# A change to a kernel

A Trainium2 kernel in raw Bass for eight cores. Each change is traced through the code before it is run; then its result is given, and at the end why.

## The inputs

From the reference program:

~~~python
D_MODEL = 1024
BATCH = 2
SEQ = 16384
DEPTH = 4
DEC_BATCH = 8
DEC_SEQ = 32
PAST_LEN = 4096
CHUNK = 64
D_MIX = D_MODEL
D_A = D_MIX // 2
N_A_HEADS = 4
A_HEAD_DIM = D_A // N_A_HEADS
GMLP_CHUNK = 128
D_B = D_MIX // 4
POOL_WINDOWS = (2, 4, 8, 16)
N_POOL_GROUPS = len(POOL_WINDOWS)
POOL_GROUP = D_B // N_POOL_GROUPS
POOL_HIST = max(POOL_WINDOWS) - 1
D_C = D_MIX - D_A - D_B
CONV_W = 3
CONV_HIST = CONV_W - 1
D_IN = 2 * D_A + D_B + 3 * D_C
D_FF = 11 * D_MODEL // 4
EPS = 1e-6
kernel_name = 'hybrid_stream_gmlp_pool_shortconv'
def setup_inputs(seed: int = 0) -> dict:
    key = jax.random.key(seed)
    ks = jax.random.split(key, 24)
    f32 = jnp.float32
    nrm = lambda k, s, sc: jax.random.normal(k, s, f32) * sc
    return {
        'x_prompt': nrm(ks[0], (BATCH, SEQ, D_MODEL), 1.0),
        'x_sample': nrm(ks[1], (DEC_BATCH, DEC_SEQ, D_MODEL), 1.0),
        'state_pool': nrm(ks[2], (DEPTH, DEC_BATCH, POOL_HIST, D_B), 1.0),
        'state_conv': nrm(ks[3], (DEPTH, DEC_BATCH, CONV_HIST, D_C), 1.0),
        'state_ffn_conv': nrm(ks[4], (DEPTH, DEC_BATCH, CONV_HIST, 2 * D_FF), 1.0),
        'norm1_g': 1.0 + nrm(ks[5], (DEPTH, D_MODEL), 0.02),
        'w_in': nrm(ks[6], (DEPTH, D_MODEL, D_IN), D_MODEL ** -0.5),
        'w_s': nrm(ks[7], (DEPTH, N_A_HEADS, GMLP_CHUNK, GMLP_CHUNK), 0.5 * GMLP_CHUNK ** -0.5),
        'b_s': 1.0 + nrm(ks[8], (DEPTH, N_A_HEADS, GMLP_CHUNK), 0.1),
        'w_pool': nrm(ks[9], (DEPTH, N_POOL_GROUPS, POOL_GROUP, POOL_GROUP), POOL_GROUP ** -0.5),
        'pool_scale': 1.0 + nrm(ks[10], (DEPTH, D_B), 0.1),
        'w_conv': nrm(ks[11], (DEPTH, CONV_W, D_C), CONV_W ** -0.5),
        'w_out': nrm(ks[12], (DEPTH, D_MIX, D_MODEL), D_MIX ** -0.5),
        'norm2_g': 1.0 + nrm(ks[13], (DEPTH, D_MODEL), 0.02),
        'w_up': nrm(ks[14], (DEPTH, D_MODEL, 2 * D_FF), D_MODEL ** -0.5),
        'w_fconv': nrm(ks[15], (DEPTH, CONV_W, 2 * D_FF), CONV_W ** -0.5),
        'b_fconv': nrm(ks[16], (DEPTH, 2 * D_FF), 0.02),
        'w_down': nrm(ks[17], (DEPTH, D_FF, D_MODEL), D_FF ** -0.5),
        'final_g': 1.0 + nrm(ks[18], (D_MODEL,), 0.02),
    }
~~~

## The kernel

This version passes the check below. Parts that the changes do not touch are left out, as marked.

~~~python
import numpy as np
import concourse.bass as bass
import concourse.mybir as mybir
from concourse.bass_utils import run_bass_kernel_spmd
F32 = mybir.dt.float32
BF16 = mybir.dt.bfloat16
F16 = mybir.dt.float16
ALU = mybir.AluOpType
AF = mybir.ActivationFunctionType
D = 1024
KC = 8
DEPTH = 4
DFF = 2816
NJ = 22
NCH = 44
# ... lines 16 to 19 left out
HALO = 384
# ... lines 21 to 31 left out
LC = SHIFT + GAP + SAMP
BSW = 128 + LC
# ... lines 34 to 38 left out
O_WF = O_WCV + DEPTH * 2 * 3
O_BF = O_WF + DEPTH * NCH * 3
# ... lines 41 to 46 left out
class Tile:
    def __init__(self, idx, tok0, T, cut, last, out=None):
# ... lines 49 to 62 left out
        self.first = idx == 0
        self.last = last
        self.nreal = T - (GAP + SAMP if last else 0)
        self.px = PX if last else 0
        self.xn = "x%d" % (idx % 2)
    def units(self, start, cut):
# ... lines 69 to 74 left out
def make_tiles():
    ts = [Tile(0, 0, 1024, (576, 640, 704, 704), False, out=(128, 256, 384, 384))]
    for i in range(1, 4):
        ts.append(Tile(i, 1024 + 896 * (i - 1), 896, (448,) * DEPTH, False))
    t0 = 1024 + 896 * 3
    ts.append(Tile(4, t0, NTOK - t0 + GAP + SAMP, (410,) * DEPTH, True))
    return ts
class Count:
    def __init__(self, step=1):
        self.handle, self.step, self.n, self.at, self.was = None, step, 0, {}, {}
    def inc(self, *key):
        self.n += self.step
        self.at[key] = self.n
        return self.handle, self.step
    def also(self, *key):
        self.at[key] = self.n
    def again(self, handle):
        self.handle, self.n, self.was, self.at = handle, 0, self.at, {}
class Queue:
# ... lines 94 to 96 left out
    def wait_ge(self, count, *key):
        if count.handle is None:
            return
        v = count.was[key]
        if self.seen.get(count, 0) < v:
            self.seen[count] = v
            self.e.wait_ge(count.handle, v)
# ... lines 104 to 106 left out
    def matmul(self, *a, **k):
        return self
    def activation(self, *a, **k):
        return self
# ... lines 111 to 122 left out
    def then_inc(self, *a):
        return self
# ... lines 125 to 143 left out
def build():
# ... lines 145 to 160 left out
    bs2_d = din("bs2", [128, DEPTH * BSW])
# ... lines 162 to 181 left out
    bs2 = sb("bs2_b", [128, DEPTH * BSW], BF16)
    wpool = sb("wpool_b", [128, DEPTH * 2, 128], BF16)
    ones_b = sb("ones_b", [128, 128], BF16)
# ... lines 185 to 220 left out
    T = TW
# ... lines 222 to 233 left out
    s_f = [[cv.skip([128, 2, FW], F32) for _ in range(NF)] for _ in range(2)]
# ... lines 235 to 237 left out
    cv.t = sb("union", [128, ub // 4], F32)
    u_b, vt, P, A1, A2, acc, Q, d_b = [cv.view(s) for s in (s_u, s_vt, s_P, s_A1, s_A2, s_acc, s_Q, s_d)]
    hid_t = cv.view(s_hid)
    at = [0]
    u_b, P, A1, A2, acc, Q, d_b, hid, ycat = [Cols(b_, at) for b_ in (u_b, P, A1, A2, acc, Q, d_b, hid_t, ycat_t)]
    fscr = [[cv.view(s) for s in r] for r in s_f]
    nq = [cv.t[:, nqo + i * SQW:nqo + (i + 1) * SQW] for i in range(6)]
    ycf = ycat_t[:].rearrange("p a b -> p (a b)").bitcast(F32)
    TN = max(t.T - t.cut[l] for t in tiles for l in range(DEPTH))
    N3, N4 = 7, 6
    hflat = h[:].rearrange("p a b -> p (a b)").bitcast(BF16)
    yflat = ycat_t[:].rearrange("p a b -> p (a b)")
    f0 = s_f[0][0][0] // 2
    fflat = cv.t[:].bitcast(BF16)[:, f0:z0 // 2]
    assert (NP + N3) * TN <= KC * (2 + TMAX) and (2 * NP - N3) * TN <= z0 // 2 - f0
    yq0 = NP * TN // 2
    assert (yq0 + 2 * YQW) <= KC * TW // 2
    def blocks(flat, at_, k, n):
        return flat[:, at_ * TN:(at_ + k) * TN].rearrange("p (a b) -> p a b", a=k)[:, :, 0:n]
    def sums(name, n):
        if name == "T1":
            return [(a, b_ - a, blocks(yflat, a, b_ - a, n)) for a, b_ in T1_AT.values()]
        if name == "T2":
            return [(0, NP, blocks(hflat, 0, NP, n))]
        if name == "T3":
            return [(0, N3, blocks(hflat, NP, N3, n)), (N3, NP - N3, blocks(fflat, 0, NP - N3, n))]
        return [(0, N4, blocks(fflat, NP - N3, N4, n)), (N4, NP - N4, blocks(fflat, NP - N3 + N4, NP - N4, n))]
    zq = cv.t[:, z0 // 4:z0 // 4 + 2 * YQW]
    yq = [zq[:, i * YQW:(i + 1) * YQW] for i in range(2)] + [ycf[:, yq0 + i * YQW:yq0 + (i + 1) * YQW] for i in range(2)]
    xflat = xbuf[1][:].rearrange("p a b -> p (a b)")
    ioff = [0]
    def ix(n, dt=F32):
        o = ioff[0]
        ioff[0] += n if dt == F32 else (n + 1) // 2
        assert ioff[0] <= KC * T1
        return xflat[:, o:o + n] if dt == F32 else xflat[:, o:ioff[0]].bitcast(BF16)[:, 0:n]
    wsTf = ix(DEPTH * 4 * 128).rearrange("p (a b) -> p a b", a=DEPTH * 4)
    maskt = ix(128)
    wsCf = ix(DEPTH * 4 * LC).rearrange("p (a b) -> p a b", a=DEPTH * 4)
    maskC = ix(LC)
    bsf = ix(DEPTH * BSW)
    bsh = ix(DEPTH * BSW, BF16)
    bsr = ix(DEPTH * BSW)
    sffn = ix(DEPTH * NCH * 2).rearrange("p (a b) -> p a b", b=2)
    ftmp = ix(DEPTH * NCH).rearrange("p (a b) -> p a b", b=1)
    dum = sb("dum", [128, 1], F32)
    accb = sb("accb", [128, 3, SQW], BF16)
# ... lines 285 to 290 stand in the diff
        return xbuf[t.idx % 2]
    def block_id(ti, l, i):
        return BLOCKS * (DEPTH * ti + l) + i
    def block_src(i):
        l, b = i // BLOCKS % DEPTH, i % BLOCKS
        if b < B_V:
            return w_in_d[l, b]
        if b < B_U:
            return w_v_d[l, b - B_V]
        if b < B_G:
            return w_in_d[l, 3 + b - B_U]
        if b == B_G:
            return w_in_d[l, 5]
        if b < B_UP:
            return w_out_d[l, b - B_O]
        if b < B_DN:
            return w_up_d[l, b - B_UP]
        return w_dn_d[l, b - B_DN, :, 0:ring_cols(b)]
    def ring_cols(b):
        if b < B_DN or (b - B_DN) % 3 < 2:
            return SLOT
        return 12 * 128
    def quadrants(ti, l, g, s_):
        pa, pb = SLOT_PAIRS[s_]
        w = ringv(block_id(ti, l, B_DN + 3 * g + s_))
        return [w[:, q * (pb - pa) * 128:(q + 1) * (pb - pa) * 128] for q in range(4)]
    def ringv(i):
        return ring[:, i % NSLOT, 0:ring_cols(i % BLOCKS)]
    def in_range(t, l, gi, s):
        if gi == 0:
            return (t.F[l] if s == 2 else t.Q[l]), t.cin[l]
        return t.cin[l], t.T
    def chunks(t, l):
        return [(a, min(128, t.T - a)) for a in range(t.V[l], t.T, 128)]
    def pieces(q0, q1):
        out = []
        a = q0
        while a < q1:
            cs = a // 128 * 128
            out.append((cs, a, min(cs + 128, q1)))
            a = out[-1][2]
# ... lines 332 to 337 stand in the diff
        m = t.D[l] + (t.T - t.D[l]) // 2
        return [(t.D[l], m), (m, t.T)]
    def ffn_items(t, l):
        out = []
        u = ffn_units(t, l)
        fs = 0
        for j0, j1, us in ((0, NFRONT, (0,)), (0, NFRONT, (1,)), (NFRONT, NJ - NBACK, (2,)),
                           (NJ - NBACK, NJ, (0,)), (NJ - NBACK, NJ, (1,))):
            for j in range(j0, j1):
                w = halves(t, l) if us[0] == 2 else [u[us[0]]]
                out.append((j, us[0], w, fs // 2 % NF, fs % 2))
                fs += len(w)
        return out
    def norm_cols(n):
        ti, l, kind, gi = n
        t = tiles[ti]
        if kind == 2:
            return mix_units(t, l)[gi]
        if l == DEPTH:
            return ffn_units(t, DEPTH - 1)[gi]
        if n[:3] == (0, 0, 1):
            r = t.nranges(0, 0) + t.nranges(0, 1)
            return (r[0], r[2], r[1])[gi]
        (a, e_), = t.nranges(l, gi)
        return a, e_
    def norm_gain(n):
        ti, l, kind, gi = n
        return O_FG if l == DEPTH else (O_G1 if kind == 1 else O_G2) + l * KC
    def order(n):
        if n[2] == 1 and n[1] > 0 and n[3] == 0:
            return [m for m, gi in DN_DONE if gi == 0]
        return list(range(KC))
    summed = {}
    for t in tiles:
        for l in range(DEPTH):
            own = [(t.idx, l, 2, 0), (t.idx, l, 2, 1)]
            if l == DEPTH - 1 and not t.last:
                own += [(t.idx + 1, 0, 1, 0), (t.idx + 1, 0, 1, 1)]
            for n in own + [(t.idx, l + 1, 1, 0), (t.idx, l + 1, 1, 1)]:
                summed[n] = len(summed) % 3
    def s_by(S, g):
        return g_s if S == "S1" and g < 2 else v_s
    def after(t, l):
        return t.idx, l + 1, 1
    def left_over(t, l):
        if l:
# ... lines 384 to 390 stand in the diff
    x_in = [Count(16) for _ in range(4)]
    x_act, x_low, cst_in, wp_in, misc_out, v_out = [Count(16) for _ in range(6)]
# ... lines 393 to 399 stand in the diff
    for nm, cs in (("ring", ring_in), ("xin", x_in), ("ini", ini), ("yout", y_out)):
        for i, c_ in enumerate(cs):
            counts["%s%d" % (nm, i)] = c_
    def pe_program(pe):
# ... lines 404 to 412 stand in the diff
            ps_use[key] = b
            return b
        def weights(i):
            pe.wait_ge(ring_in[i % NSLOT], i)
            return ringv(i)
        def norm_sum(n):
            c0, c1 = norm_cols(n)
            b = bank(("sum",) + n, (a_rs,) + n)
            pe.wait_ge(v_init, "ones")
            if n[:3] == (0, 0, 1):
                src = hid_t if n[3] == 0 else ycat_t
                off = norm_cols((0, 0, 1, 1))[1] - norm_cols((0, 0, 1, 1))[0] if n[3] == 2 else 0
                for k in range(KC):
                    pe.wait_ge(*((v_sq,) if n[3] == 0 and k % 2 else (a_sq,)), *n, k)
                    ins = pe.e.matmul(ps[:, b, 0:c1 - c0], ones_b[:], src[:, k, off:off + c1 - c0], start=k == 0, stop=k == KC - 1)
            else:
                pe.wait_ge(*((g_sq,) if n[1:3] == (0, 1) else (v_sq,)), *n, "sum")
                ins = pe.e.matmul(ps[:, b, 0:c1 - c0], ones_b[:], accb[:, summed[n], 0:c1 - c0], start=True, stop=True)
            ins.then_inc(*s_sum.inc(*n))
        def features(i, j, t, l, c0, c1, key, freed, done, gi, first=False):
            wv = weights(i).rearrange("p (t k m) -> p t k m", t=2, k=KC)
            b = bank(key, freed)
            n = (t.idx, l, 1, gi)
            for k in range(KC):
                pe.wait_ge(v_h, *n, k if first and not (t.last and gi) else "all")
                ins = pe.e.matmul(ps[:, b, 0:c1 - c0], wv[:, j, k, :], h[:, k, 2 + c0:2 + c1], start=k == 0, stop=k == KC - 1)
            ins.then_inc(*done)
        def v_chunk(t, l, c_):
            t0, L = c_
            i = block_id(t.idx, l, B_V)
            w0 = weights(i).rearrange("p (k m) -> p k m", k=4)
            w1 = weights(i + 1).rearrange("p (k m) -> p k m", k=4)
            key = (t.idx, l, "v", t0 // 128)
            b = bank(key, (a_in,) + key)
            if t.idx == 0 and l == 0 and t0 < 96:
                pe.wait_ge(v_h, 0, 0, 1, 2, "all")
            pe.wait_ge(v_h, t.idx, l, 1, 0, "all")
            if t0 + L > t.cin[l]:
                pe.wait_ge(v_h, t.idx, l, 1, 1, "all")
            for k in range(KC):
                ins = pe.e.matmul(ps[0:L, b, :], h[:, k, 2 + t0:2 + t0 + L], (w0, w1)[k // 4][:, k % 4, :], start=k == 0, stop=k == KC - 1)
            ins.then_inc(*s_in.inc(*key))
        def mixer(t, l):
            ti = t.idx
            T = t.T
            for gi in range(2):
                if gi == 1:
                    for c_ in chunks(t, l):
                        if c_[0] + c_[1] <= t.cin[l]:
                            v_chunk(t, l, c_)
                for x_, (s, j) in enumerate(IN_ORDER):
                    if gi == 0 and x_ == 2:
                        for n in left_over(t, l):
                            norm_sum(n)
                    if gi == 0 and x_ == 5 and not left_over(t, l):
                        norm_sum((0, 0, 1, 2))
                        norm_sum((0, 0, 1, 1))
                    c0, c1 = in_range(t, l, gi, s)
                    key = (ti, l, gi, s, j)
                    freed = (v_q, ti, l, gi, j) if s == 1 else (a_in,) + key
                    features(block_id(ti, l, s), j, t, l, c0, c1, key, freed, s_in.inc(*key), gi, x_ == 0)
            for c_ in chunks(t, l):
# ... lines 475 to 489 stand in the diff
                    i = 0
                    while i < len(pcs):
                        cs, a, e_ = pcs[i]
                        if cs + 128 > T:
                            pe.e.matmul(ps[:, b, a - q0:e_ - q0], ones_b[r0:r0 + 2, :], bs2[r0:r0 + 2, o_ + 128:o_ + 128 + LC],
                                        start=first_m, stop=False)
                            i += 1
                        elif a > cs or e_ < cs + 128:
                            pe.e.matmul(ps[:, b, a - q0:e_ - q0], ones_b[r0:r0 + 2, :], bs2[r0:r0 + 2, o_ + a - cs:o_ + e_ - cs],
                                        start=first_m, stop=False)
                            i += 1
                        else:
                            j_ = i
                            while j_ < len(pcs) and pcs[j_][0] + 128 <= min(T, q1):
                                j_ += 1
                            nchk = j_ - i
                            rhs = bs2[r0:r0 + 2, o_:o_ + 128]
                            bo = ps[:, b, a - q0:a - q0 + 128 * nchk]
                            if nchk > 1:
                                rhs = rhs.rearrange("p (c q) -> p c q", c=1).broadcast_to([2, nchk, 128])
                                bo = bo.rearrange("p (c q) -> p c q", c=nchk)
                            pe.e.matmul(bo, ones_b[r0:r0 + 2, :], rhs, start=first_m, stop=False)
                            i = j_
# ... lines 513 to 518 stand in the diff
                        if cs + 128 > T:
                            L, wm = T - cs, wsC
# ... lines 521 to 527 stand in the diff
                             s_mix.inc(ti, l, gi, 6 + j), 1)
                for j in range(2):
                    b = bank((ti, l, "p", gi, j), (a_mix, ti, l, gi, j))
                    pe.wait_ge(wp_in, "wp")
                    pe.wait_ge(v_d, ti, l, j)
                    pe.e.matmul(ps[:, b, 0:q1 - q0], wpool[:, l * 2 + j, :], d_b[:, j, q0:q1], start=True, stop=True).then_inc(
                        *s_mix.inc(ti, l, gi, 4 + j))
                if gi == 1:
                    norm_sum((ti, l, 2, 0))
                for m in range(KC):
                    wv = weights(block_id(ti, l, B_O + m // 2)).rearrange("p (t k m) -> p t k m", t=2, k=KC)
                    b = bank((ti, l, "o", m, gi), (v_x, ti, l, 2, m, gi))
                    for x_, k in enumerate((0, 1, 2, 3, 6, 7, 4, 5)):
                        if 4 <= k < 6:
                            pe.wait_ge(a_mix, ti, l, gi, k - 4)
                        else:
                            pe.wait_ge(v_mix, ti, l, gi, k)
                        ins = pe.e.matmul(ps[:, b, 0:q1 - q0], wv[:, m % 2, k, :], ycat[:, k, q0:q1], start=x_ == 0, stop=x_ == KC - 1)
                    ins.then_inc(*s_out.inc(ti, l, m, gi))
        def ffn(t, l):
            ti = t.idx
            for x_, (j, u, us, fi, fh) in enumerate(ffn_items(t, l)):
                wv = weights(block_id(ti, l, B_UP + j)).rearrange("p (k t m) -> p k t m", k=KC, t=2)
                n = us[0][1] - us[0][0]
                if u == 2 and turn[0] % 2:
                    turn[0] += 1
                for t_ in range(2):
                    for hf, (a, e_) in enumerate(us):
                        b = bank((ti, l, "up", j, u, t_, hf), (v_up, ti, l, j, u, t_))
                        if not t.first:
                            pe.wait_ge(a_hist, ti, l, "h")
                        for k in range(KC):
                            pe.wait_ge(v_h, ti, l, 2, min(u, 1), k if x_ == 0 and t_ == 0 else "all")
                            ins = pe.e.matmul(ps[:, b, 0:n + 2], wv[:, k, t_, :], h[:, k, a:e_ + 2], start=k == 0, stop=k == KC - 1)
                    ins.then_inc(*s_up.inc(ti, l, j, u, t_))
                if x_ == 0:
                    norm_sum((ti, l, 2, 1))
            units = ffn_units(t, l)
            nu = t.T - t.cut[l]
            ahead = l == DEPTH - 1 and not t.last
            def gate_of(k, gi):
                pe.wait_ge(g_gate, ti, l, k, 2 if NFRONT <= k < NJ - NBACK else gi)
            def product(name, g, pa=0, pb=NP):
                n = nu
                A, S, T_ = {"P1": (0, None, None), "P2": (1, None, None), "P3": (1, "S4", None), "P4": (3, None, "T4"),
                            "P5": (2, "S1", "T1"), "P6": (0, "S2", "T2"), "P7": (2, "S3", "T3")}[name]
                if name == "P3" and g == NG - 1:
                    A = 2
                fresh = name in ("P1", "P2", "P5") and pa == 0
                b_name = "dA" if name in ("P1", "P6", "P7", "P4") else "dB" if name in ("P5", "P3") else "dC"
                key = (ti, l, b_name, g)
                if fresh:
                    freed = {"dA": (v_x, ti, l, 1, 2 * g + 1, 1), "dB": (v_x, ti, l, 1, 2 * g, 0), "dC": (v_x, ti, l, 1, 2 * g, 1)}
                    ps_at[key] = bank(key, freed[b_name])
                b = ps_at[key]
# ... lines 583 to 585 left out
                for p in range(pa, pb):
# ... lines 587 to 592 left out
                    if T_:
                        i_ = [x for x, (a, k, _) in enumerate(sums(T_, n)) if a <= p < a + k][0]
# ... lines 595 to 597 left out
                    else:
                        k, gi = {"P1": (p, 1), "P2": (NP + p, 1), "P3": (NP + p, 0)}[name]
                        gate_of(k, gi)
                        rhs = hid[:, k, units[gi][0]:units[gi][1]]
                    ins = pe.e.matmul(ps[:, b, 0:n], w, rhs, start=fresh and p == 0, stop=p == NP - 1,
                                      skip_group_check=name in before)
# ... lines 604 to 608 left out
            def plain(m, gi):
                b = bank((ti, l, "d", m, gi), (v_x, ti, l, 1, m, gi))
                c0, c1 = units[gi]
                for k in range(NJ):
# ... lines 613 to 615 left out
                    ins = pe.e.matmul(ps[:, b, 0:c1 - c0], w[:, (c % 16) * 128:(c % 16 + 1) * 128], hid[:, k, c0:c1],
# ... lines 617 to 661 left out
    def act_program(act):
        turn = [0]
        holder = {}
        def copy(out, in_, done, func=AF.Copy, **kw):
            return act.e.activation(out=out, in_=in_, func=func, **kw).then_inc(*done)
        def rs(n):
# ... lines 668 to 671 left out
            copy(r, ps[:, ps_use.get(("sum",) + n, 0), 0:c1 - c0], a_rs.inc(*n, "ln"), AF.Ln, bias=C(O_EPS), scale=1.0 / D)
            act.wait_ge(a_rs, *n, "ln")
            copy(r, r, a_rs.inc(*n), AF.Exp, scale=-0.5)
        def square(n, p, src):
# ... lines 676 to 682 left out
            else:
                turn[0] += 1
                slot = 2 + turn[0] % (4 if n[2] == 2 else 2)
            own = (n[2], slot)
            if own in holder:
                act.wait_ge(*holder[own])
            holder[own] = ((g_sq,) + n + (p,)) if 0 < p < KC - 2 else (by,) + n + ("sum",)
            ps_use[("sq",) + n + (p,)] = slot
            act.wait_ge(*src)
            copy(bufs[slot][:, 0:c1 - c0], xap(t)[:, k, c0:c1], a_sq.inc(*n, p), AF.Square)
        def direct(n, buf, off, ks, src):
            c0, c1 = norm_cols(n)
            for k in ks:
                act.wait_ge(*src(k))
                copy(buf[:, k, off:off + c1 - c0], xap(tiles[0])[:, k, c0:c1], a_sq.inc(*n, k), AF.Square)
        def v_chunk(t, l, c_):
            t0, L = c_
            ci = t0 // 128
            key = (t.idx, l, "v", ci)
            b = ps_use.get(key, 0)
            act.wait_ge(s_in, *key)
            if t.last and L < 128:
                copy(vt[0:L, ci, :], ps[0:L, b, :], a_in.inc(*key, "vt"))
                if l:
                    act.wait_ge(v_out, l - 1)
                copy(vf[0:L, :], ps[0:L, b, :], a_in.inc(*key))
            else:
                copy(vt[0:L, ci, :], ps[0:L, b, :], a_in.inc(*key))
        def mixer(t, l):
# ... lines 712 to 717 left out
            else:
                act.wait_ge(v_init, "hist")
                act.wait_ge(s_sum, 0, 0, 1, 0)
            if ti:
                act.wait_ge(a_hist, ti - 1, l, "p")
            copy(P[:, :, F:F + 16], phist[:, l, :, :], a_hist.inc(ti, l, "P"))
            if not t.first:
                copy(h[:, :, 0:2], hhist[:, l, :, :], a_hist.inc(ti, l, "h"))
            for gi in range(2):
# ... lines 727 to 730 left out
                for x_, (s, j) in enumerate(IN_ORDER):
                    if gi == 0 and x_ == 2:
                        for n in left_over(t, l):
                            rs(n)
                        copy(Q[:, :, Q0:Q0 + 2], qhist[:, l, :, :], a_hist.inc(ti, l, "Q"))
                    if gi == 0 and x_ == 3 and not left_over(t, l):
                        direct((0, 0, 1, 2), ycat_t, norm_cols((0, 0, 1, 1))[1] - norm_cols((0, 0, 1, 1))[0], range(KC),
                               lambda k: (x_low, "x"))
                        direct((0, 0, 1, 1), ycat_t, 0, range(KC), lambda k: (x_in[1], 0, 1))
                    if gi == 0 and x_ == 5 and not left_over(t, l):
                        rs((0, 0, 1, 2))
                        rs((0, 0, 1, 1))
                    c0, c1 = in_range(t, l, gi, s)
                    key = (ti, l, gi, s, j)
                    b = ps_use.get(key, 0)
                    if s == 0:
                        act.wait_ge(s_in, *key)
                        copy(acc[:, j, c0:c1], ps[:, b, 0:c1 - c0], a_in.inc(*key))
                    elif s == 2:
                        act.wait_ge(s_in, *key)
                        if t.last and gi == 1:
                            copy(P[:, j, 16 + c0:16 + s0], ps[:, b, 0:s0 - c0], a_in.inc(*key, "p"))
                            copy(P[:, j, 16 + PX + s0:16 + PX + c1], ps[:, b, s0 - c0:c1 - c0], a_in.inc(*key))
                        else:
                            copy(P[:, j, 16 + c0:16 + c1], ps[:, b, 0:c1 - c0], a_in.inc(*key))
            if t.last:
                act.wait_ge(ini[6], "i")
                act.wait_ge(ini[7], "i")
                act.wait_ge(a_in, ti, l, 1, 2, 1)
                copy(P[:, :, s0 + PX:s0 + PX + 16], pso[:, l, 1, :, :], a_hist.inc(ti, l, "Ps"))
                act.wait_ge(v_q, ti, l, 1, 1)
                copy(Q[:, :, s0:s0 + 2], qso[:, l, 1, :, :], a_hist.inc(ti, l, "Qs"))
                act.wait_ge(a_hist, ti, l, "Qs")
            act.wait_ge(a_hist, ti, l, "Q")
            for j in range(2):
                act.wait_ge(v_q, ti, l, 1, j)
                copy(acc[:, j, M:T], Q[:, j, 2 + M:2 + T], a_conv.inc(ti, l, j), AF.Identity, scale=C(O_WCV + (l * 2 + j) * 3 + 2))
            if not t.last:
                copy(qhist[:, l, :, :], Q[:, :, T:T + 2], a_hist.inc(ti, l, "q"))
            else:
                e0 = TAIL0 - t.tok0
                copy(qso[:, l, 0, :, :], Q[:, :, e0:e0 + 2], a_hist.inc(ti, l, "q0"))
                copy(qso[:, l, 1, :, :], Q[:, :, T:T + 2], a_hist.inc(ti, l, "q"))
            act.wait_ge(a_in, ti, l, 1, 2, 1)
            if not t.last:
                copy(phist[:, l, :, :], P[:, :, T:T + 16], a_hist.inc(ti, l, "p"))
            else:
                act.wait_ge(a_hist, ti, l, "Ps")
                copy(pso[:, l, 0, :, :], P[:, :, e0:e0 + 16], a_hist.inc(ti, l, "p0"))
                copy(pso[:, l, 1, :, :], P[:, :, T + PX:T + PX + 16], a_hist.inc(ti, l, "p"))
            for c_ in chunks(t, l):
# ... lines 782 to 792 stand in the diff
                    copy(ycat[:, 4 + j, q0:q1], ps[:, ps_use.get((ti, l, "p", gi, j), 0), 0:q1 - q0], a_mix.inc(ti, l, gi, j),
                         AF.Identity, scale=C(O_PSC + l * 2 + j))
                if gi == 1:
# ... lines 796 to 801 stand in the diff
            ahead = [((ti + 1, 0, 1, i), k) for i in range(2) for k in range(KC)] if l == DEPTH - 1 and not t.last else []
            held = {}
            def silu(x_):
                j, u, us, fi, fh = items[x_]
                n = us[0][1] - us[0][0]
                buf = fscr[0][fi][:, fh:fh + len(us), 0:n]
                act.wait_ge(v_up, ti, l, j, u, 0)
                if t.last and u:
                    act.wait_ge(g_fix, l, j, u, 0)
                copy(buf, buf, a_gate.inc(ti, l, j, u), AF.Silu)
            for x_, (j, u, us, fi, fh) in enumerate(items):
                np_ = len(us)
                n = us[0][1] - us[0][0]
                if j == NFRONT and not t.last:
                    act.wait_ge(v_h, ti, l, 2, 1, "all")
                    copy(hhist[:, l, :, :], h[:, :, T:T + 2], a_hist.inc(ti, l, "keep"))
                for hf in range(np_):
                    if (fi, fh + hf) in held:
                        act.wait_ge(g_gate, *held[fi, fh + hf])
                    held[fi, fh + hf] = (ti, l, j, u)
                for t_ in range(2):
                    c = t_ * NJ + j
                    b = ps_use.get((ti, l, "up", j, u, t_, 0), 0)
                    act.wait_ge(s_up, ti, l, j, u, t_)
                    if t.last and u:
                        p1 = T - us[-1][0] + 2
                        w_ = T - (TAIL0 - t.tok0)
                        sv = ps[:, b + np_ - 1, p1 - 2 * w_:p1].rearrange("p (s w) -> p s w", w=w_)[:, :, w_ - 2:w_]
                        copy(upst[:, l, c, :, :], sv, a_up.inc(ti, l, j, u, t_, "state"))
                    copy(fscr[t_][fi][:, fh:fh + np_, 0:n], ps[:, b:b + np_, 2:n + 2], a_up.inc(ti, l, j, u, t_), AF.Identity,
                         bias=C(O_BF + l * NCH + c), scale=C(O_WF + (l * NCH + c) * 3 + 2))
                if x_ == 0:
                    rs((ti, l, 2, 1))
                else:
                    silu(x_ - 1)
                if u == 2 and ahead:
                    n_, k = ahead.pop(0)
                    square(n_, k, (x_in[(ti + 1) % 2 * 2 + n_[3]], ti + 1, n_[3]))
            silu(len(items) - 1)
            act.e.activation(out=dum[:], in_=C(O_EPS), func=AF.Ln).then_inc(*a_gate.inc(ti, l, "table"))
            ahead = l == DEPTH - 1 and not t.last
            if ahead:
                rs((ti + 1, 0, 1, 0))
                rs((ti + 1, 0, 1, 1))
            if t.last:
                act.wait_ge(v_out, l)
            for m, gi in DN_DONE:
# ... lines 849 to 863 left out
    def dve_program(dve):
# ... lines 865 to 868 left out
        def scale(n, ka, kb):
# ... lines 870 to 872 left out
            dve.wait_ge(a_rs, *n)
# ... lines 874 to 879 left out
            if kb == KC and n[1] < DEPTH:
                if t.last and c1 == t.T:
# ... lines 882 to 886 left out
        def tail(n):
            c0, c1 = norm_cols(n)
            bufs = nq if n[2] == 2 else yq
            p6, p7, p0 = [bufs[ps_use.get(("sq",) + n + (k,), 0)][:, 0:c1 - c0] for k in (6, 7, 0)]
            dve.wait_ge(a_sq, *n, 7)
# ... lines 892 to 895 left out
        def prep():
# ... lines 897 to 899 left out
            tt(wsT[:], wsTf, maskt.rearrange("p (a b) -> p a b", a=1).broadcast_to([128, nm, 128]), ALU.mult, v_prep.inc("ws"))
            tt(wsC[:], wsCf[0:LC], maskC[0:LC].rearrange("p (a b) -> p a b", a=1).broadcast_to([LC, nm, LC]), ALU.mult,
               v_prep.inc("wc"))
            dve.e.tensor_copy(out=bsh, in_=bsf).then_inc(*v_prep.inc("bh"))
            dve.wait_ge(v_prep, "bh")
            tt(bsr, bsf, bsh, ALU.subtract, v_prep.inc("br"))
            dve.wait_ge(v_prep, "br")
            dve.e.tensor_scalar(out=bsf, in0=bsh, scalar1=C(O_M01), scalar2=None, op0=ALU.mult).then_inc(*v_prep.inc("bm"))
            dve.wait_ge(v_prep, "bm")
            stt(bs2[:], bsr, C(O_M01 + 1), bsf, ALU.mult, ALU.add, v_prep.inc("mix"))
        def prep2():
# ... lines 911 to 913 left out
            tt(fix[:], sffn, wf[:, :, 0:1].broadcast_to([128, nn, 2]), ALU.mult, v_prep.inc("f0"))
            tt(ftmp, sffn[:, :, 1:2], wf[:, :, 1:2], ALU.mult, v_prep.inc("f1"))
            dve.wait_ge(v_prep, "f1")
            tt(fix[:, :, 0:1], fix[:, :, 0:1], ftmp, ALU.add, v_prep.inc("fix"))
        def add(t, l, kind, m, gi, c0, c1, src):
            x = xap(t)
            dve.wait_ge(s_out if kind == 2 else s_dn, t.idx, l, m, gi)
            b = ps_use.get((t.idx, l, src, m, gi), 0)
            tt(x[:, m, c0:c1], ps[:, b, 0:c1 - c0], x[:, m, c0:c1], ALU.add, v_x.inc(t.idx, l, kind, m, gi))
        def mixer(t, l):
# ... lines 924 to 926 left out
            units = mix_units(t, l)
            for gi in range(2):
# ... lines 929 to 934 left out
                if gi == 1 and t.first and l < 2:
                    (prep, prep2)[l]()
                c0, c1 = in_range(t, l, gi, 1)
                for j in range(2):
                    dve.wait_ge(s_in, ti, l, gi, 1, j)
                    dve.wait_ge(a_in, ti, l, gi, 0, j)
                    tt(Q[:, j, 2 + c0:2 + c1], ps[:, ps_use.get((ti, l, gi, 1, j), 0), 0:c1 - c0], acc[:, j, c0:c1], ALU.mult,
                       v_q.inc(ti, l, gi, j))
            for j in range(2):
                wc = O_WCV + (l * 2 + j) * 3
                dve.wait_ge(v_q, ti, l, 1, j)
                dve.wait_ge(a_conv, ti, l, j)
# ... lines 947 to 950 left out
            dve.wait_ge(a_hist, ti, l, "q")
            for j in range(2):
                for half in range(2):
                    src = A1 if half == 0 else A2
                    p0, p1 = half * 64, half * 64 + 64
                    for x_, (a, e_, o) in enumerate([(M, s0, 0), (s0, T, PX)] if t.last else [(M, T, 0)]):
                        stt(d_b[p0:p1, j, a:e_], src[p0:p1, j, 16 + o + a:16 + o + e_], cst[p0:p1, O_INVW + j:O_INVW + j + 1],
                            P[p0:p1, j, 16 + o + a:16 + o + e_], ALU.mult, ALU.subtract, v_d.inc(ti, l, j, half, x_))
                    if t.first:
                        a0 = 16 + HALO
                        dve.wait_ge(v_d, ti, l, j, half, 0)
                        tt(src[p0:p1, j, a0:a0 + 16], src[p0:p1, j, a0:a0 + 16],
                           cst[p0:p1, O_INVC + 16 * j:O_INVC + 16 * j + 16], ALU.mult, v_d.inc(ti, l, j, half, "cnt"))
                        dve.wait_ge(v_d, ti, l, j, half, "cnt")
                        tt(d_b[p0:p1, j, HALO:HALO + 16], src[p0:p1, j, a0:a0 + 16], P[p0:p1, j, a0:a0 + 16], ALU.subtract,
                           v_d.inc(ti, l, j, half, "own"))
                v_d.also(ti, l, j)
            for gi, (q0, q1) in enumerate(units):
                n = q1 - q0
                for hd in range(4):
                    dve.wait_ge(s_mix, ti, l, gi, hd)
                    dve.wait_ge(a_in, ti, l, "u", hd, gi)
                    tt(ycat[:, hd, q0:q1], ps[:, ps_use.get((ti, l, "mix", gi, hd), 0), 0:n], u_b[:, hd, q0:q1], ALU.mult,
                       v_mix.inc(ti, l, gi, hd))
                if t.last:
                    dve.wait_ge(v_out, l)
                for j in range(2):
                    dve.wait_ge(s_mix, ti, l, gi, 6 + j)
                    dve.wait_ge(v_conv, ti, l, j)
                    tt(ycat[:, 6 + j, q0:q1], ps[:, ps_use.get((ti, l, "g", gi, j), 0), 0:n], acc[:, j, q0:q1], ALU.mult,
# ... lines 981 to 983 left out
                for m in range(KC):
                    add(t, l, 2, m, gi, q0, q1, "o")
# ... lines 986 to 988 left out
        def ffn(t, l):
            ti, T = t.idx, t.T
            units = ffn_units(t, l)
            nu = T - t.cut[l]
            B12, B11 = [hid_t[:, 0:NP, c0 - t.base:c1 - t.base] for c0, c1 in units]
            B22, B21 = [hid_t[:, NP:NJ, c0 - t.base:c1 - t.base] for c0, c1 in units]
            def gates_of(k, gi):
                dve.wait_ge(g_gate, ti, l, k, 2 if NFRONT <= k < NJ - NBACK else gi)
            for x_, (j, u, us, fi, fh) in enumerate(ffn_items(t, l)):
                np_ = len(us)
                n = us[0][1] - us[0][0]
                for t_ in range(2):
                    c = t_ * NJ + j
                    wo = O_WF + (l * NCH + c) * 3
                    b = ps_use.get((ti, l, "up", j, u, t_, 0), 0)
                    buf = fscr[t_][fi][:, fh:fh + np_, 0:n]
                    dve.wait_ge(a_up, ti, l, j, u, t_)
                    stt(buf, ps[:, b:b + np_, 1:n + 1], C(wo + 1), buf, ALU.mult, ALU.add, v_up.inc(ti, l, j, u, t_, 1))
                    dve.wait_ge(v_up, ti, l, j, u, t_, 1)
                    stt(buf, ps[:, b:b + np_, 0:n], C(wo), buf, ALU.mult, ALU.add, v_up.inc(ti, l, j, u, t_))
# ... lines 1009 to 1018 left out
            ahead = l == DEPTH - 1 and not t.last
# ... lines 1020 to 1039 left out
            def part(name, g, m, gi, bank_of, before=None):
# ... lines 1041 to 1043 left out
                c0, c1 = units[gi]
                b = ps_use.get((ti, l, bank_of, g), 0)
# ... lines 1046 to 1048 left out
                tt(x[:, m, c0:c1], ps[:, b, 0:c1 - c0], x[:, m, c0:c1], ALU.add, done)
# ... lines 1050 to 1067 left out
            if not t.last:
                dve.wait_ge(a_hist, ti, l, "keep")
# ... lines 1070 to 1107 left out
            add(t, l, 1, 6, 0, units[0][0], units[0][1], "d")
# ... lines 1109 to 1111 left out
            add(t, l, 1, 7, 0, units[0][0], units[0][1], "d")
# ... lines 1113 to 1117 left out
            if t.first and l < DEPTH - 1 and t.V[l + 1] < HALO:
                a0 = t.V[l + 1]
                dve.wait_ge(v_x, ti, l, 1, 5, 0)
                dve.wait_ge(a_sq, *after(t, l), 0, KC - 1)
# ... lines 1122 to 1126 left out
            if ahead:
                scale((ti + 1, 0, 1, 1), 0, KC)
                add(t, l, 1, 6, 1, units[1][0], units[1][1], "d")
                add(t, l, 1, 7, 1, units[1][0], units[1][1], "d")
                tail(after(t, l) + (0,))
            else:
                scale(after(t, l) + (0,), 0, 4)
                add(t, l, 1, 6, 1, units[1][0], units[1][1], "d")
                scale(after(t, l) + (0,), 4, KC)
                add(t, l, 1, 7, 1, units[1][0], units[1][1], "d")
            tail(after(t, l) + (1,))
        dve.e.memset(phist[:], 0.0).then_inc(*v_init.inc("p"))
        dve.e.memset(qhist[:], 0.0).then_inc(*v_init.inc("q"))
        dve.e.memset(hhist[:], 0.0).then_inc(*v_init.inc("hist"))
        dve.e.memset(ones_b[:], 1.0).then_inc(*v_init.inc("ones"))
# ... lines 1142 to 1154 left out
    def pool_program(pool):
# ... lines 1156 to 1163 left out
        def sum_square(n, k):
            if 0 < k < KC - 2:
                c0, c1 = norm_cols(n)
                bufs = nq if n[2] == 2 else yq
                s_, p = [bufs[ps_use.get(("sq",) + n + (i,), 0)][:, 0:c1 - c0] for i in (k, 0)]
                pool.wait_ge(a_sq, *n, k)
# ... lines 1170 to 1172 left out
        def tail(n):
            c0, c1 = norm_cols(n)
            p6, p7, p0 = [yq[ps_use.get(("sq",) + n + (k,), 0)][:, 0:c1 - c0] for k in (6, 7, 0)]
            pool.wait_ge(a_sq, *n, 7)
# ... lines 1177 to 1179 left out
        def mixer(t, l):
# ... lines 1181 to 1184 left out
            pool.wait_ge(a_hist, ti, l, "P")
            pool.wait_ge(a_in, ti, l, 1, 2, 1)
            if t.last:
                pool.wait_ge(a_hist, ti, l, "Ps")
# ... lines 1189 to 1199 left out
            for gi in range(2):
                if gi == 1:
                    refill(block_id(ti, l, B_G), (s_mix, ti, l, 1, 7))
# ... lines 1203 to 1206 left out
        def ffn(t, l):
            ti, T = t.idx, t.T
            items = ffn_items(t, l)
            ahead = [((ti + 1, 0, 1, i), k) for i in range(2) for k in range(KC)] if l == DEPTH - 1 and not t.last else []
            def gate(x_):
# ... lines 1212 to 1214 left out
                pool.wait_ge(a_gate, ti, l, j, u)
                pool.wait_ge(v_up, ti, l, j, u, 1)
                if t.last and u:
# ... lines 1218 to 1226 left out
            for x_, (j, u, us, fi, fh) in enumerate(items):
# ... lines 1228 to 1234 left out
                if t.last and u:
                    a0 = T - SAMP - us[-1][0]
                    pool.wait_ge(v_prep, "fix")
# ... lines 1238 to 1275 left out
    def sp_program(sp):
        stored = [0]
        def store(dst, src):
            i = stored[0]
            stored[0] += 1
            sp.e.dma_start(out=dst, in_=src).then_inc(*y_out[i % 4].inc(i // 4))
        def stores(n):
# ... lines 1283 to 1285 left out
            a, e_ = max(c0, HALO if t.first else 0), min(c1, t.nreal)
            o0 = t.tok0 + a - HALO
            step = 2 if t.last and n[3] == 1 else KC
            for k in range(0, KC, step):
                sp.wait_ge(v_h, *n, k + step - 1)
                store(yT_d[:, k:k + step, o0:o0 + e_ - a], x[:, k:k + step, a:e_])
# ... lines 1292 to 1297 left out
        def load_x(t):
            stored_all()
            if t.idx == 1:
                sp.wait_ge(v_prep, "fix")
# ... lines 1302 to 1313 left out
        for i, (dst, src) in enumerate([
                (wsTf, wsT_d), (maskt, mask_d), (wsCf[0:LC], wsC_d), (maskC[0:LC], maskC_d), (bsf, bs2_d), (sffn, sffn_d),
                (pso[:, :, 1, :, :], spool_d), (qso[:, :, 1, :, :], sconv_d)]):
            sp.e.dma_start(out=dst, in_=src).then_inc(*ini[i].inc("i"))
        for t in tiles:
            at[0] = t.base
            for l in range(DEPTH):
                if l == 0 and t.idx:
                    stores((t.idx - 1, DEPTH, 1, 1))
                if l == 2 and not t.last:
                    load_x(tiles[t.idx + 1])
                if t.last:
                    L = t.T % 128
                    sp.wait_ge(a_in, t.idx, l, "v", t.T // 128)
                    sp.e.dma_start(out=o_v[:, l, :], in_=vf[L - SAMP:L, :]).then_inc(*v_out.inc(l))
# ... lines 1329 to 1331 left out
        sp.wait_ge(a_hist, tl, DEPTH - 1, "p")
        sp.wait_ge(a_up, tl, DEPTH - 1, NJ - 1, 1, 1)
# ... lines 1334 to 1342 left out
    with ExitStack() as es:
        for nm, c_ in counts.items():
            c_.again(es.enter_context(nc.semaphore(nm)))
        block = es.enter_context(nc.Block())
        @block.sync
        def _(e):
            sp_program(Queue(e))
        @block.gpsimd
        def _(e):
            pool_program(Queue(e))
        @block.tensor
        def _(e):
            pe_program(Queue(e))
        @block.scalar
        def _(e):
            act_program(Queue(e))
        @block.vector
        def _(e):
# ... lines 1361 to 1367 left out
def prep_shared(inp):
# ... lines 1369 to 1407 left out
    bsl = np.zeros((128, DEPTH, BSW), np.float32)
    for hd in range(4):
        for r in range(2):
            p = 32 * hd + r
            bsl[p, :, 0:128] = bs[:, hd]
            bsl[p, :, 128:128 + SHIFT] = bs[:, hd, 0:SHIFT]
            bsl[p, :, 128 + s0:] = bs[:, hd, 0:SAMP]
    sh["bs2"] = bsl.reshape(128, DEPTH * BSW)
# ... lines 1416 to 1446 left out
def run(inp):
# ... lines 1448 to 1459 left out
    for c in range(8):
# ... lines 1461 to 1475 left out
        in_maps.append(m)
# ... lines 1477 to 1505 left out
~~~

## The check

Each version is built for the chip and then run in the instruction-level simulator with its race detector on. The run must end, and the outputs must be finite and agree with the reference within bounds. A version can fail by a data race, a semaphore race, a deadlock, NaN or inf, wrong values, a read of memory that it has not written, or a refusal by the build. The simulator fills memory that was never written with NaN and refuses most reads of bytes that still belong to an earlier tile.

## Change 1, to the kernel above

~~~diff
--- before.py
+++ after.py
@@ -285,6 +285,7 @@
     vf = ycf[0:LC, KC * TW // 2 - 512:KC * TW // 2]
     ps = nc.alloc_psum_tensor("ps", [128, 8, 512], F32)
     ps_use = {}
+    ps_before = {}
     def C(off, n=1):
         return cst[:, off:off + n]
     def xap(t):
@@ -332,6 +333,8 @@
         return out
     def mix_units(t, l):
         return [(t.M[l], t.cut[l]), (t.cut[l], t.T)]
+    def filled(t, gi):
+        return not t.first and not (t.last and gi)
     def ffn_units(t, l):
         return [(t.D[l], t.cut[l]), (t.cut[l], t.T)]
     def halves(t, l):
@@ -384,7 +387,7 @@
             return [(t.idx, l, 1, 1)]
         return [] if t.first else [(t.idx - 1, DEPTH, 1, 0), (t.idx - 1, DEPTH, 1, 1)]
     s_in, s_mix, s_out, s_sum, s_up, s_dn = [Count() for _ in range(6)]
-    a_hist, a_in, a_conv, a_mix, a_sq, a_rs, a_up, a_gate = [Count() for _ in range(8)]
+    a_hist, a_in, a_conv, a_mix, a_sq, a_rs, a_up, a_gate, a_fill = [Count() for _ in range(9)]
     v_init, v_prep, v_q, v_conv, v_d, v_mix, v_x, v_sq, v_h, v_up, v_t, v_s = [Count() for _ in range(12)]
     g_box, g_sq, g_fix, g_gate, g_s = [Count() for _ in range(5)]
     ring_in = [Count(16) for _ in range(NSLOT)]
@@ -393,7 +396,7 @@
     ini = [Count(16) for _ in range(8)]
     y_out = [Count(16) for _ in range(4)]
     counts = dict(s_in=s_in, s_mix=s_mix, s_out=s_out, s_sum=s_sum, s_up=s_up, s_dn=s_dn, a_hist=a_hist, a_in=a_in,
-                  a_conv=a_conv, a_mix=a_mix, a_sq=a_sq, a_rs=a_rs, a_up=a_up, a_gate=a_gate, v_init=v_init,
+                  a_conv=a_conv, a_mix=a_mix, a_sq=a_sq, a_rs=a_rs, a_up=a_up, a_gate=a_gate, a_fill=a_fill, v_init=v_init,
                   v_prep=v_prep, v_q=v_q, v_conv=v_conv, v_d=v_d, v_mix=v_mix, v_x=v_x, v_sq=v_sq, v_h=v_h, v_up=v_up, v_t=v_t,
                   v_s=v_s, g_s=g_s, g_box=g_box, g_sq=g_sq, g_fix=g_fix, g_gate=g_gate, x_act=x_act, x_low=x_low, cst_in=cst_in,
                   wp_in=wp_in, misc_out=misc_out, v_out=v_out)
@@ -404,9 +407,13 @@
         turn = [0]
         holder = {}
         ps_at = {}
+        kept = []
         def bank(key, freed):
+            if turn[0] % 8 in kept:
+                turn[0] += 1
             b = turn[0] % 8
             turn[0] += 1
+            ps_before[key] = holder.get(b)
             if b in holder:
                 pe.wait_ge(*holder[b])
             holder[b] = freed
@@ -475,15 +482,30 @@
                 if c_[0] + c_[1] > t.cin[l]:
                     v_chunk(t, l, c_)
             units = mix_units(t, l)
+            if filled(t, 0):
+                last = 1 if filled(t, 1) else 0
+                bb = bank((ti, l, "bias"), (a_fill, ti, l, last, 3))
+                kept.append(bb)
             for m in range(4):
                 for gi, (c0, c1) in enumerate(units):
+                    if filled(t, 0) and m < 2:
+                        hd = 2 * m + gi
+                        r0 = 32 * hd
+                        pe.wait_ge(v_prep, "mix")
+                        if hd:
+                            pe.wait_ge(s_mix, ti, l, "bias", hd - 1)
+                        pe.e.matmul(ps[:, bb, 128 * hd:128 * hd + 128], ones_b[r0:r0 + 2, :], bs2[r0:r0 + 2, l * BSW:l * BSW + 128],
+                                    start=True, stop=True).then_inc(*s_mix.inc(ti, l, "bias", hd))
                     key = (ti, l, "u", m, gi)
                     features(block_id(ti, l, B_U + m // 2), m % 2, t, l, c0, c1, key, (a_in,) + key, s_in.inc(*key), 1)
             for gi, (q0, q1) in enumerate(units):
                 pcs = pieces(q0, q1)
                 banks = [bank((ti, l, "mix", gi, hd), (v_mix, ti, l, gi, hd)) for hd in range(4)]
+                fill = filled(t, gi)
+                if fill and (gi or not filled(t, 1)):
+                    kept.clear()
                 pe.wait_ge(v_prep, "mix")
-                for hd in range(4):
+                for hd in range(0 if fill else 4):
                     r0, o_ = 32 * hd, l * BSW
                     b = banks[hd]
                     first_m = True
@@ -513,6 +535,8 @@
                         first_m = False
                 for hd in range(4):
                     b = banks[hd]
+                    if fill:
+                        pe.wait_ge(a_fill, ti, l, gi, hd)
                     for pi, (cs, a, e_) in enumerate(pcs):
                         ci = cs // 128
                         pe.wait_ge(a_in, ti, l, "v", ci)
@@ -521,7 +545,8 @@
                         else:
                             L, wm = 128, wsT
                         ins = pe.e.matmul(ps[:, b, a - q0:e_ - q0], vt[0:L, ci, hd * 128:(hd + 1) * 128],
-                                          wm[0:L, l * 4 + hd, a - cs:e_ - cs], start=False, stop=pi == len(pcs) - 1)
+                                          wm[0:L, l * 4 + hd, a - cs:e_ - cs], start=False, stop=pi == len(pcs) - 1,
+                                          skip_group_check=fill)
                     ins.then_inc(*s_mix.inc(ti, l, gi, hd))
                 for j in range(2):
                     features(block_id(ti, l, B_G), j, t, l, q0, q1, (ti, l, "g", gi, j), (v_mix, ti, l, gi, 6 + j),
@@ -782,11 +807,34 @@
                 if c_[0] + c_[1] > t.cin[l]:
                     v_chunk(t, l, c_)
             units = mix_units(t, l)
+            def fill(gi, hd):
+                key = (ti, l, "mix", gi, hd)
+                b, bb = ps_use.get(key, 0), ps_use.get((ti, l, "bias"), 0)
+                q0, q1 = units[gi]
+                if ps_before.get(key):
+                    act.wait_ge(*ps_before[key])
+                act.wait_ge(s_mix, ti, l, "bias", 3)
+                i0, i1 = -(-q0 // 128) * 128, q1 // 128 * 128
+                src = ps[:, bb, 128 * hd:128 * hd + 128]
+                nc_ = (i1 - i0) // 128
+                if q0 < i0:
+                    act.e.activation(out=ps[:, b, 0:i0 - q0], in_=src[:, 128 - (i0 - q0):128], func=AF.Copy).then_inc(
+                        *a_fill.inc(ti, l, gi, hd))
+                if i1 < q1:
+                    act.e.activation(out=ps[:, b, i1 - q0:q1 - q0], in_=src[:, 0:q1 - i1], func=AF.Copy).then_inc(
+                        *a_fill.inc(ti, l, gi, hd))
+                act.e.activation(out=ps[:, b, i0 - q0:i1 - q0].rearrange("p (c q) -> p c q", c=nc_),
+                                 in_=src.rearrange("p (c q) -> p c q", c=1).broadcast_to([128, nc_, 128]), func=AF.Copy).then_inc(
+                    *a_fill.inc(ti, l, gi, hd))
             for m in range(4):
                 for gi, (c0, c1) in enumerate(units):
                     key = (ti, l, "u", m, gi)
                     act.wait_ge(s_in, *key)
                     copy(u_b[:, m, c0:c1], ps[:, ps_use.get(key, 0), 0:c1 - c0], a_in.inc(*key))
+                    if filled(t, 0) and m >= 2 and (m, gi) != (3, 1):
+                        fill(0, 2 * (m - 2) + gi)
+                        if m == 3:
+                            fill(0, 3)
             for gi, (q0, q1) in enumerate(units):
                 for j in range(2):
                     act.wait_ge(s_mix, ti, l, gi, 4 + j)
@@ -796,6 +844,8 @@
                     rs((ti, l, 2, 0))
                 for m in range(KC):
                     square((ti, l, 2, gi), m, (v_x, ti, l, 2, m, gi))
+                    if gi == 0 and m >= 4 and filled(t, 1):
+                        fill(1, m - 4)
         def ffn(t, l):
             ti, T = t.idx, t.T
             items = ffn_items(t, l)
~~~

### Trace

1. The hunks in order.
 - `ps_before` is a new Python dict.
 - `filled(t, gi)` is true for both units of tiles 1 to 3, for unit 0 of tile 4, and never for tile 0.
 - `a_fill` is a new Count, also entered in `counts`, so it gets a semaphore.
 - PE `bank` skips a bank in `kept` and records the previous holder in `ps_before[key]`.
 - PE mixer allots a "bias" bank `bb`, puts four 128-column bias products in it between the first u products, and keeps it out of rotation.
 - For filled units the bias matmuls into the mix banks are dropped. The PE waits for `a_fill` and accumulates with `start=False` from its first matmul.
 - ACT `fill` copies bias columns from `bb` into the mix banks. It is called in the u loop for unit 0 and after squares 4 to 7 for unit 1.

2. Banks of the u products. Let the bias bank be B. `kept.append(bb)` follows, and the eight u products run over m, then gi: u(0,0)=B+1, u(0,1)=B+2, u(1,0)=B+3, u(1,1)=B+4, u(2,0)=B+5, u(2,1)=B+6, u(3,0)=B+7. The turn then skips B, so u(3,1)=B+1, waiting for the ACT copy of u(0,0). The four mix banks of unit 0 are B+2, B+3, B+4 and B+5, last used by u(0,1), u(1,0), u(1,1) and u(2,0).

3. Do the matmuls without `start` add to the fill or overwrite it? On the Trainium skill's PSUM page, ScalarE writes leave `has_written` alone. A start matmul clears the whole bank's bits for the quadrants it writes, and matmul writes set bits in the written columns. So the columns filled must lie inside those written by the bank's last matmul group. The u groups write `ps[:, b, 0:c1 - c0]` on 128 partitions, hence all four quadrants.

4. Widths. Tiles 1 to 3 have T=896 and cut 448. Unit 1 is 448 wide and unit 0 is at most 448, so u(0,1) and u(1,1) cover unit 0; u(1,0) and u(2,0) have exactly its width.

5. Tile 4 is the suspicion: is T-410, the width of u(0,1), less than unit 0's width? T depends on omitted constants. `product` settles it: `P3` streams `hid[:, k, units[0][0]:units[0][1]]` into `ps[:, b, 0:n]` with `n = nu = t.T - t.cut[l]`, so cut-D equals T-cut. Tile 0 agrees: 576-128=448=1024-576 and 704-384=320=1024-704. In tiles 1 to 3 this forces D=0. In tile 4, T-410=410-D, and D=0 as in the other tiles without `out` gives T=820, both units 410. M is set in an omitted line; with M=0 there too, u(0,1) has 410 columns and covers the fill. The equality of widths closes the suspicion for unit 0, subject to M not lying below D.

6. Unit 1 of tiles 1 to 3. After mix at B+2..B+5, the two g features take B+6 and B+7. B is still kept, since `kept.clear()` needs `gi or not filled(t, 1)`. So p0=B+1 and p1=B+2. The o products take B+3, B+4, B+5, B+6, B+7, B+1, B+2, B+3. Mix banks of unit 1 are B+4 to B+7, last written by o1 to o4. Those have unit 0's width, which by the P3 equality is 448 with M=D=0; unit 1 is 448. Each o group starts with `start=x_ == 0` and leaves bits set on columns 0..447. The bits cover the fill.

7. Does the fill cover every column exactly once? Unit 0: q0=0, q1=448, i0=0, i1=384: columns 384..447 from source 0:64, columns 0..383 as three copies. Unit 1: q0=448, i0=512, i1=896: columns 0..63 from source 64:128, then three chunks at 64..447. Tile 4: i1=384, 26 columns from source 0:26. The source is position within the chunk, as in the removed `o_ + a - cs`. Covered.

8. The bias products. Each is `start=True, stop=True` on 128 columns at 128*hd. A later start clears bits only, so earlier data stay, and nothing accumulates there. They use different row groups, 32*hd, in one bank, which the PSUM page says must be synchronised; `pe.wait_ge(s_mix, ti, l, "bias", hd - 1)` does that. `bs2` is ready through `v_prep "mix"`, and `ones_b` is written before the norm sums that waited for it.

9. Order of the ACT writes, unit 0. fill(0,0) follows the copy of u(2,0), fill(0,1) that of u(2,1), then fill(0,2) and fill(0,3) follow u(3,0). Each waits for `ps_before[key]`, an `a_in` of a u that ACT already copied, so its own earlier read of the bank has completed. Those copies waited on `s_in`, so the PE write is ordered too. PE writes none of B+2..B+5 in between. `s_mix bias 3` makes `bb` complete.

10. Unit 1: `ps_before` is `v_x(ti,l,2,1..4,0)`, the DVE add that read o1 to o4; DVE had waited on `s_out`. Both earlier accesses are ordered before the fill. PE then waits `a_fill(ti,l,gi,hd)`. `inc` is called two times on one key and `at[key]` keeps the last count, so the wait covers all pieces, and ACT is the only incrementer. DVE reads after `s_mix`, which follows that wait.

11. When is `bb` reused? `kept.clear()` comes after the mix banks are allotted. In tiles 1 to 3, g0 of unit 1 takes B and waits its holder `(a_fill, ti, l, 1, 3)`, ACT's last read. In tile 4, p0 of unit 0 takes B and waits `(a_fill, ti, l, 0, 3)`. Ordered.

12. Deadlock? Unit 0 fills need bias product 3, issued before u(1,1); PE needs the fills only at the mix accumulation. Unit 1 fills need unit 0's o products, DVE adds and squares 4 to 7, all upstream of PE's unit 1 mix. The squares' slot waits name Pool or DVE sums; Pool's printed wait on `(s_mix, ti, l, 1, 7)` stands in its gi=1 turn, but the sum lines beside it are left out. o7 at B+3 waits `v_x` of o0, already issued. No cycle is seen in printed lines.

13. Two passes: `ps_before.get(key)` guards only a wait, and increments do not depend on it, so counts agree. `kept` and `holder` are rebuilt for each run.

14. Operands: ACT reads and writes fp32 PSUM, the writes being 4-byte; the source repeats through a step-0 dimension with counts 3 by 128, and each output stays in one bank. Copy is in every table set. `skip_group_check` is already used by the kernel in `product`.

15. Nothing found fails. The riskiest access is the `start=False` matmul onto ScalarE-written columns. It is closed by the equal unit widths that `P3` requires, and by the bank rotation that puts u or o groups there last. The residual doubts are the omitted M values and Pool's sum lines. The forecast is a pass.

Verdict before the run: it passes the check (chance of passing: 84 in 100).

### Result

The version passed the check. It also gave the right result on a Trainium2 chip.

## Why change 1 passed

A near version failed with a data race:

~~~text
PsumBankConflict: PSUM bank conflict (core 0): Activation READ(ps) and the earlier PE WRITE(ps) both use PSUM bank 0, partitions 0-31, and nothing orders them: the earlier instruction is PE instruction #6026 and engine Activation is only synchronized with PE instructions through #6025.
Prior Instruction I-12828 :  PE Matmult out=[dt.float32@ps_set+384:[[4096, 128], [1, 128]]] in=[dt.bfloat16@bs2_b_set+69120:[[720, 2], [1, 128]], dt.bfloat16@ones_b_set+12288:[[128, 2], [1, 128]]] start_tensor_calc=True stop_tensor_calc=True tile_size=(32, 128) tile_position=(96, 0)  update:S[s_mix]++1
[cut]
~~~

From that version to this one:

~~~diff
--- before.py
+++ after.py
@@ -488,12 +488,13 @@
                 kept.append(bb)
             for m in range(4):
-                if filled(t, 0):
-                    pe.wait_ge(v_prep, "mix")
-                    if m:
-                        pe.wait_ge(s_mix, ti, l, "bias", m - 1)
-                    pe.e.matmul(ps[:, bb, 128 * m:128 * m + 128], ones_b[32 * m:32 * m + 2, :],
-                                bs2[32 * m:32 * m + 2, l * BSW:l * BSW + 128], start=True, stop=True).then_inc(
-                        *s_mix.inc(ti, l, "bias", m))
                 for gi, (c0, c1) in enumerate(units):
+                    if filled(t, 0) and m < 2:
+                        hd = 2 * m + gi
+                        r0 = 32 * hd
+                        pe.wait_ge(v_prep, "mix")
+                        if hd:
+                            pe.wait_ge(s_mix, ti, l, "bias", hd - 1)
+                        pe.e.matmul(ps[:, bb, 128 * hd:128 * hd + 128], ones_b[r0:r0 + 2, :], bs2[r0:r0 + 2, l * BSW:l * BSW + 128],
+                                    start=True, stop=True).then_inc(*s_mix.inc(ti, l, "bias", hd))
                     key = (ti, l, "u", m, gi)
                     features(block_id(ti, l, B_U + m // 2), m % 2, t, l, c0, c1, key, (a_in,) + key, s_in.inc(*key), 1)
@@ -813,5 +814,5 @@
                 if ps_before.get(key):
                     act.wait_ge(*ps_before[key])
-                act.wait_ge(s_mix, ti, l, "bias", hd)
+                act.wait_ge(s_mix, ti, l, "bias", 3)
                 i0, i1 = -(-q0 // 128) * 128, q1 // 128 * 128
                 src = ps[:, bb, 128 * hd:128 * hd + 128]
@@ -832,6 +833,7 @@
                     copy(u_b[:, m, c0:c1], ps[:, ps_use.get(key, 0), 0:c1 - c0], a_in.inc(*key))
                     if filled(t, 0) and m >= 2 and (m, gi) != (3, 1):
-                        for hd in {(2, 1): [0], (3, 0): [1, 2, 3]}.get((m, gi), []):
-                            fill(0, hd)
+                        fill(0, 2 * (m - 2) + gi)
+                        if m == 3:
+                            fill(0, 3)
             for gi, (q0, q1) in enumerate(units):
                 for j in range(2):
~~~

The riskiest place is the shared bias bank: PE writes four 128-column pieces into it and ACT reads them, all in one bank. The rule, from the Trainium skill's PSUM page and from the message, is that two engines need ordering per bank and quadrant. Disjoint columns do not help.

In the near version product `m` was issued before the u products of `m`, and a fill waited only for its own product, `act.wait_ge(s_mix, ti, l, "bias", hd)`. `fill(0, 0)` ran after ACT's copy of u(2,1). ACT had then seen PE through u(2,1), and the next PE instruction is the bias product of m=3.

The message fits. The write is at `ps_set+384`, which is 128*3, with `tile_position=(96, 0)`, so head 3. It is #6026, and ACT is synchronized through #6025. The message does not name the reading instruction; `fill(0, 0)` is likely, since the fills at (3,0) follow the s_in wait of u(3,0), which PE issues after product 3.

Now `act.wait_ge(s_mix, ti, l, "bias", 3)` puts every read after the last write. Issuing the products under `m < 2` also places product 3 before u(1,1), ahead of the first fill. Either edit alone would seem to order the pair (not run). Later reuse is held off by `if turn[0] % 8 in kept`, then by the holder `(a_fill, ti, l, last, 3)`.

The trace in hindsight. The forecast was right. 

Step 9 decided it: "`s_mix bias 3` makes `bb` complete" is the line that the near version lacked. Step 12 correctly placed product 3 before u(1,1).

Step 15 instead ranked the `start=False` matmul onto ScalarE-written columns as riskiest; the near run points at the bias bank.

Step 6 rests on a guess, "by the P3 equality is 448 with M=D=0": that equality uses `ffn_units` and fixes D only, while M is set in a left-out line. Step 5 infers tile 4's D and T=820 in the same way.

The pass leaves no visible error from those doubts, nor from Pool's left-out sums, but does not show the values of M or T.

To carry over. When several PE products into one PSUM bank and quadrant feed reads by another engine, check that each read waits for the last product written there, or that the later products wait for the read; a wait for just the product whose columns it reads is not enough.
